# A change to a kernel

A Trainium2 kernel in Tile. Each change is traced through the code before it is run; then its result is given, and at the end why.

## The inputs

From the reference program:

~~~python
D_MODEL = 1024
BATCH = 1
SEQ = 1024
DEPTH = 1
N_META = 16
POOL_WIDTH = D_MODEL // 2
POOL_WINDOWS = (2, 4, 8, 16)
POOL_GROUP = POOL_WIDTH // len(POOL_WINDOWS)
N_HEADS = 8
HEAD_DIM = 64
ATTN_WIDTH = N_HEADS * HEAD_DIM
Q_BLOCK = 128
RMS_EPS = 1e-6
IN_SIZES = (POOL_WIDTH, POOL_WIDTH, ATTN_WIDTH, ATTN_WIDTH, ATTN_WIDTH, ATTN_WIDTH, N_HEADS, D_MODEL, D_MODEL)
N_IN = 2 * POOL_WIDTH + 4 * ATTN_WIDTH + N_HEADS + 2 * D_MODEL
kernel_name = "gated_pool_forgetting_attn_hybrid"
_drawn_inputs = setup_inputs
def setup_inputs(seed: int = 0) -> dict:
    key = jax.random.key(seed)
    ks = jax.random.split(key, 12)
    f0 = sum(IN_SIZES[:6])
    x = jax.random.normal(ks[0], (BATCH, SEQ, D_MODEL), jnp.float32)
    meta_tokens = jax.random.normal(ks[1], (N_META, D_MODEL), jnp.float32)
    norm_g = 1.0 + 0.02 * jax.random.normal(ks[2], (DEPTH, D_MODEL), jnp.float32)
    w_in = jax.random.normal(ks[3], (DEPTH, D_MODEL, N_IN), jnp.float32) * D_MODEL ** -0.5
    w_in = w_in.at[:, :, f0:f0 + N_HEADS].multiply(0.1)
    b_forget = (jnp.linspace(1.0, 6.0, N_HEADS, dtype=jnp.float32)[None, :]
                + 0.1 * jax.random.normal(ks[4], (DEPTH, N_HEADS), jnp.float32))
    pool_w = jax.random.normal(ks[5], (DEPTH, len(POOL_WINDOWS), POOL_GROUP, POOL_GROUP), jnp.float32) * POOL_GROUP ** -0.5
    pool_scale = 1.0 + 0.1 * jax.random.normal(ks[6], (DEPTH, POOL_WIDTH), jnp.float32)
    w_up_pool = jax.random.normal(ks[7], (DEPTH, POOL_WIDTH, D_MODEL), jnp.float32) * POOL_WIDTH ** -0.5
    w_up_attn = jax.random.normal(ks[8], (DEPTH, ATTN_WIDTH, D_MODEL), jnp.float32) * ATTN_WIDTH ** -0.5
    w_out = jax.random.normal(ks[9], (DEPTH, D_MODEL, D_MODEL), jnp.float32) * D_MODEL ** -0.5
    final_norm_g = 1.0 + 0.02 * jax.random.normal(ks[10], (D_MODEL,), jnp.float32)
    return {"x": x, "meta_tokens": meta_tokens, "norm_g": norm_g, "w_in": w_in,
            "b_forget": b_forget, "pool_w": pool_w, "pool_scale": pool_scale,
            "w_up_pool": w_up_pool, "w_up_attn": w_up_attn, "w_out": w_out,
            "final_norm_g": final_norm_g}
def setup_inputs(seed=0):
    import zlib
    import numpy as np
    out = dict(_drawn_inputs(seed))
    spreads = {}
    factors = {'meta_tokens': 5.035, 'norm_g': 6.331, 'final_norm_g': 2.922}
    for name, (base, spread) in spreads.items():
        noise = np.random.default_rng([zlib.crc32(name.encode()), seed]).standard_normal(out[name].shape)
        drawn = base * np.exp(spread * noise) if base else spread * noise
        out[name] = __import__('jax').numpy.asarray(drawn.astype(out[name].dtype))
    for name, factor in factors.items():
        out[name] = (out[name] * factor).astype(out[name].dtype)
    return out
~~~

## The kernel

This version passes the check below. Parts that the changes do not touch are left out, as marked.

~~~python
from contextlib import ExitStack
import concourse.bass as bass
import concourse.tile as tile
from concourse import mybir
from concourse._compat import with_exitstack
from concourse.masks import make_identity
F32 = mybir.dt.float32
F32R = mybir.dt.float32r
AF = mybir.ActivationFunctionType
ALU = mybir.AluOpType
AX = mybir.AxisListType
D = 1024
NM = 16
SEQ = 1024
L = NM + SEQ
KO = D // 128
H = 8
EPS = 1e-6
NEG = -1e30
KB = 128
NB = 9
KS = tuple(min(KB * b, L - KB) for b in range(NB))
OWN = L - KB * (NB - 1)
COL_U, COL_Z, COL_Q, COL_K, COL_V, COL_ZA = 0, 512, 1024, 1536, 2048, 2560
COL_F, COL_GP, COL_GA = 3072, 3080, 4104
PIECES = ((0, 384), (384, 768), (768, 1040))
# ... lines 27 to 34 stand in the diff
TAIL = 900.0
FIRST = 2200.0
NPH = 3
LAG = 2
NRC = 2
EVAC = (((0, 1),), ((0,), (1,)))
WARM = (4, 0)
def r32(ap):
    return ap.bitcast(F32)
def mm_ns(n):
    return max(n * 0.4219, 107.0)
@with_exitstack
def tile_hybrid_block(ctx, tc, x, meta, norm_g, w_in, b_forget, pool_w, pool_scale,
# ... lines 48 to 55 left out
    PS = bass.MemoryType.PSUM
# ... lines 57 to 59 left out
    cst = ctx.enter_context(tc.tile_pool(name="cst", bufs=1))
    HX = ExitStack()
    hp = HX.enter_context(tc.tile_pool(name="hp", bufs=1, side="right"))
    fill_up(cst, "lead")
    wp = ctx.enter_context(tc.tile_pool(name="wp", bufs=2))
    gp = ctx.enter_context(tc.tile_pool(name="gp", bufs=13))
    stg = ctx.enter_context(tc.tile_pool(name="stg", bufs=2))
    sm = ctx.enter_context(tc.tile_pool(name="sm", bufs=2))
    fill_up(sm, "rest")
    A = ExitStack()
    ap_ = A.enter_context(tc.tile_pool(name="ap", bufs=1))
# ... lines 71 to 76 stand in the diff
    ctx.enter_context(tc.manual_schedule(engines={mybir.EngineType.PE}))
    ident = at_.tile([128, 128], F32, name="ident")
    make_identity(nc, ident)
    epsp = cst.tile([128, 1], F32, name="epsp")
    nc.vector.memset(epsp, -0.5)
    mask = at_.tile([KB, KB], F32, name="mask")
    nc.vector.memset(mask, 0.0)
    nc.gpsimd.affine_select(out=mask, in_=mask, pattern=[[1, KB]], compare_op=ALU.is_ge, fill=NEG,
                            base=0, channel_multiplier=-1)
    tail = at_.tile([KB, OWN], F32, name="tail")
    nc.vector.memset(tail, 0.0)
    nc.gpsimd.affine_select(out=tail, in_=tail, pattern=[[1, OWN]], compare_op=ALU.is_ge, fill=NEG,
                            base=KB - OWN, channel_multiplier=-1)
    nc.gpsimd.affine_select(out=tail, in_=tail, pattern=[[0, OWN]], compare_op=ALU.is_ge, fill=NEG,
                            base=OWN - KB, channel_multiplier=1)
    own = at_.tile([KB, 1], F32, name="own")
    nc.vector.memset(own, 1.0)
    nc.gpsimd.affine_select(out=own, in_=own, pattern=[[0, 1]], compare_op=ALU.is_ge, fill=0.0,
                            base=OWN - KB, channel_multiplier=1)
    negc = at_.tile([KB, NB, H], F32, name="negc")
# ... lines 97 to 126 left out
    def split_w(srcs, pool=None, tags=("wh", "wl")):
        raw = wp.tile([128, KO, 128], F32, name="raw")
        k0 = 0
        for s in srcs:
            nc.sync.dma_start(raw[:, k0:k0 + s.shape[1], :], s)
            k0 += s.shape[1]
        hi = (pool or wp).tile([128, KO, 128], F32R, name="whi", tag=tags[0])
        lo = (pool or wp).tile([128, KO, 128], F32R, name="wlo", tag=tags[1])
        for k in range(0, KO, 4):
            nc.scalar.activation(hi[:, k:k + 4], raw[:, k:k + 4], AF.Copy)
        for k in range(0, KO, 2):
            ins = nc.gpsimd.tensor_tensor(lo[:, k:k + 2], raw[:, k:k + 2], r32(hi[:, k:k + 2]), op=ALU.subtract)
        los.append(ins)
        return hi, lo
    def w_chunk(col, **kw):
        return split_w([w_in2[:, :, col:col + 128]], **kw)
    def g_mm3(ps, terms):
        seq = [(lh, rh) for lh, ll, rh, rl in terms] + [(lh, rl) for lh, ll, rh, rl in terms] + \
              [(ll, rh) for lh, ll, rh, rl in terms]
        n = ps.shape[-1]
# ... lines 147 to 155 stand in the diff
        for _ in g:
            pass
    gb = [psG.tile([128, 512], F32, name=f"gb{j}") for j in range(2)]
    junk = gp.tile([128, D], F32, name="junk", tag="g")
    def norm_load(i):
        c0 = i * 128
        n = min(128, L - c0)
        xt = ap_.tile([128, D], F32, name="xt", tag="s", bufs=6)
        nc.sync.dma_start(xt[:n], meta if n < 128 else x2[c0:c0 + n, :])
        return xt
# ... lines 166 to 173 left out
    def norm_t(i0, xt, n, parts=(0, 1)):
        c0 = i0 * 128
        if n < 128:
            both = psT.tile([128, KO, n], F32, name="pt")
# ... lines 178 to 185 left out
        for j in parts:
            if (2 * i0 + j) % 3 == 2:
                pt = psG.tile([128, 4, 128], F32, name="pn")
            else:
                pt = psT.tile([128, 4, 128], F32, name="pt")
            for i in range(4):
                nc.tensor.transpose(pt[:, i, :n], xt[:n, (4 * j + i) * 128:(4 * j + i + 1) * 128], ident[:n, :n])
            h_ = hh4[j][:, :, c0:c0 + n]
            nc.scalar.activation(h_, pt[:, :, :n], AF.Copy)
            last = nc.vector.tensor_tensor(hl4[j][:, :, c0:c0 + n], pt[:, :, :n], r32(h_), op=ALU.subtract)
# ... lines 196 to 202 left out
    def alloc_q(p, zero=True):
        for e in range(2):
            QA[p, e] = gp.tile([128, SEQ], F32R, name="qa", tag="g")
            QL[p, e] = gp.tile([128, SEQ], F32R, name="ql", tag="g")
# ... lines 207 to 211 left out
    def keys_of(t0, t1):
        r = [(0, min(t1, SEQ) - t0, t0 + NM)]
        if t1 > SEQ:
            r.append((SEQ - t0, t1 - t0, 0))
        return [(slice(a, b), slice(d, d + b - a)) for a, b, d in r]
    def q_piece(p, w, c0, c1):
        ps = yield from g_proj(w, c0, c1)
# ... lines 219 to 233 left out
    def k_piece(p, w, t0, t1):
        ps = yield from g_proj(w, t0, t1)
        for group in EVAC[p > 0]:
            for e in group:
                a, o = rows(e)
                for c, d in keys_of(t0, t1):
                    nc.scalar.activation(KA[p, e][a, d], ps[a, c], AF.Copy)
            for e in group:
                a, o = rows(e)
                for c, d in keys_of(t0, t1):
                    nc.vector.tensor_tensor(KA[p, e][o, d], ps[a, c], r32(KA[p, e][a, d]), op=ALU.subtract)
    def v_piece(p, w, t0, t1):
        ps = yield from g_proj(w, t0, t1)
        for c, d in keys_of(t0, t1):
            nc.scalar.activation(VT[p][:, d], ps[:, c], AF.Copy)
    def v_alloc(p):
# ... lines 250 to 256 stand in the diff
                nc.tensor.transpose(pt[:, n], VT[p][:, KS[b]:KS[b] + KB], ident)
                n += 1
                yield 109.0
        for e in range(2):
            n = 0
            for b0, b1 in parts:
                pv = pt[:, n:n + b1 - b0]
                n += b1 - b0
                vh = V[p, e][:, b0:b1, e, :]
                nc.scalar.activation(vh, pv[:, :, e, :], AF.Copy)
                nc.vector.tensor_tensor(V[p, e][:, b0:b1, 1 - e, :], pv[:, :, e, :], r32(vh), op=ALU.subtract)
    def f_q(p):
        w = w_chunk(COL_Q + p * 128)
        alloc_q(p)
        for c0, c1 in HALVES:
            yield from q_piece(p, w, c0, c1)
    def f_k(p):
        w = w_chunk(COL_K + p * 128)
        alloc_k(p)
        for c0, c1 in PIECES:
            yield from k_piece(p, w, c0, c1)
    def f_v(p):
# ... lines 279 to 281 left out
        for c0, c1 in PIECES:
            yield from v_piece(p, w, c0, c1)
            if c0:
                yield from v_blocks(p, {384: (1, 3), 768: (3, 6)}[c0])
    spill, stores, evacs = {}, [], []
    def f_raw(key, col):
        w = w_chunk(col)
        dt = dr.tile([128, SEQ], F32, name=f"sp_{key[0]}{key[1]}")
        spill[key] = dt
        for c0, c1 in HALVES:
            ps = yield from g_proj(w, c0, c1)
            st = stg.tile([128, 512], F32, name="st")
            evacs.append(nc.scalar.activation(st, ps, AF.Copy))
            stores.append(nc.sync.dma_start(dt[:, c0:c1], st))
    def f_u(g):
# ... lines 297 to 299 left out
        for c0, c1 in PIECES:
            ps = yield from g_proj(w, c0, c1)
# ... lines 302 to 305 left out
            stores.append(last)
    class Fill:
        def __init__(self):
            self.must, self.free, self.debt, self.now, self.cur, self.last = [], [], 0.0, 0, None, None
        def add(self, name, g, gate=0, apart=False):
            self.must.append((name, g, gate, apart))
        def add_free(self, g):
            self.free.append(("free", g, 0, False))
        def _step(self):
            if self.cur is None:
                m = self.must[0] if self.must else None
                if m and m[2] <= self.now and not (m[3] and self.last != "free" and self.free):
                    self.cur = self.must.pop(0)
                elif self.free:
                    self.cur = self.free.pop(0)
# ... lines 321 to 327 left out
        def pull(self, ns):
            self.debt += ns
            while self.debt > 0:
# ... lines 331 to 335 left out
        def until(self, *names):
            while any(m[0] in names for m in self.must) or (self.cur is not None and self.cur[0] in names):
                assert self._step() is not None
            self.debt = min(self.debt, 0.0)
        def drain(self):
            while self._step() is not None:
                pass
    F = Fill()
    SM = ExitStack()
    SM.enter_context(tc.manual_schedule())
# ... lines 346 to 359 left out
    def load_raw(col, pool=None, tag="raw", parts=1):
        raw = (pool or wp).tile([128, KO, 128], F32, name="raw", tag=tag)
        for k in range(0, KO, KO // parts):
            nc.sync.dma_start(raw[:, k:k + KO // parts], w_in2[:, k:k + KO // parts, col:col + 128])
        return raw
    def split_hi(raw, pool, tag):
        hi = pool.tile([128, KO, 128], F32R, name="whi", tag=tag)
        nc.scalar.activation(hi, raw, AF.Copy)
        return hi
    def split_lo(raw, hi, pool, tag):
        lo = pool.tile([128, KO, 128], F32R, name="wlo", tag=tag)
        nc.gpsimd.tensor_tensor(lo, raw, r32(hi), op=ALU.subtract)
# ... lines 372 to 384 left out
    wq = [wp.tile([128, KO, 128], F32R, name=n, tag=t) for n, t in (("whi", "wh"), ("wlo", "wl"))]
# ... lines 386 to 392 left out
    hk_ = split_hi(rk, wp, "wh")
    wk = split_lo(rk, hk_, wp, "wl")
# ... lines 395 to 398 left out
    for t0, t1 in ((0, 256), (256, 512), (512, 768), (768, L)):
        todo += [("q", t0, min(t1, SEQ)), ("k", t0, t1), ("v", t0, t1)]
    for n, (kind, t0, t1) in enumerate(todo):
        if n + 4 < 8:
            xts[n + 4] = norm_load(n + 4)
        if kind == "q":
            run(q_piece(0, wq, t0, t1))
        elif kind == "k":
            run(k_piece(0, wk, t0, t1))
        else:
            g = v_piece(0, wv, t0, t1)
# ... lines 410 to 421 left out
        if n == 2:
            zero_q(0)
        if n == 4:
            wf = at_.tile([128, KO, H], F32, name="wf", bufs=1)
            nc.sync.dma_start(wf, w_in2[:, :, COL_F:COL_F + H])
        if n == 8:
            wfs = at_.tile([128, KO, 2 * H], F32R, name="wfs", bufs=1)
            nc.vector.tensor_copy(wfs[:, :, :H], wf)
            nc.vector.tensor_tensor(wfs[:, :, H:], wf, r32(wfs[:, :, :H]), op=ALU.subtract)
# ... lines 431 to 436 stand in the diff
    nc.sync.dma_start(psc, pool_scale[0].rearrange("(g c) -> c g", c=128))
    SM.close()
    def gates():
        fT = gp.tile([16, L], F32, name="fT", tag="g")
        tri = gp.tile([KB, 2, KB], F32, name="tri", tag="g")
        nc.gpsimd.memset(tri, 1.0)
        nc.gpsimd.affine_select(out=tri[:, 0, :], in_=tri[:, 0, :], pattern=[[1, KB]], compare_op=ALU.is_ge,
                                fill=0.0, base=0, channel_multiplier=-1)
        for t0, t1 in PIECES:
            ps = pj.tile([128, 512], F32, name="pj")
            for i in range(2 * KO):
                nc.tensor.matmul(ps[:16, :t1 - t0], wfs[:, i % KO, :], (hh if i < KO else hl)[i % KO][:, t0:t1],
                                 start=(i == 0), stop=(i == 2 * KO - 1))
            for c, d in keys_of(t0, t1):
                nc.vector.tensor_copy(fT[:, d], ps[:16, c])
        F.pull(LATENCY)
        pt = psT.tile([128, 512], F32, name="pt")
        for b in range(NB):
            nc.tensor.transpose(pt[:, b * 16:(b + 1) * 16], fT[:, KS[b]:KS[b] + KB], ident[:16, :16])
        fz = sm.tile([KB, 384], F32, name="fz", bufs=1)
        z, lf, u, d, one = [fz[:, n * NB * H:(n + 1) * NB * H].rearrange("p (b h) -> p b h", h=H) for n in range(5)]
        car = at_.tile([KB, NB, H], F32, name="car", bufs=1)
        pv = pt[:, :NB * 16].rearrange("p (b j h) -> p b j h", j=2, h=H)
        bb = bfb[:, None, :].to_broadcast([KB, NB, H])
# ... lines 461 to 477 left out
        F.pull(8 * LATENCY)
        pc = psT.tile([128, 512], F32, name="pt")
        lff = lf.rearrange("p b h -> p (b h)")
        nc.tensor.matmul(pc[:KB, :NB * H], tri[:, 0, :], lff, start=True, stop=True)
        nc.tensor.matmul(pc[:KB, 128:128 + NB * H], tri[:, 1, :], lff, start=True, stop=True)
        nc.vector.memset(car[:, 0, :], 0.0)
        for b in range(1, NB):
            nc.vector.tensor_tensor(car[:, b, :], car[:, b - 1, :], pc[:KB, 128 + (b - 1) * H:128 + b * H], op=ALU.add)
        nc.vector.tensor_tensor(negc, car, pc[:KB, :NB * H].rearrange("p (b h) -> p b h", h=H), op=ALU.add)
        F.pull(LATENCY)
    pw = wp.tile([128, KO, 128], F32, name="raw")[:, :4]
# ... lines 489 to 495 left out
    for p in range(4):
        for n in ("y", "y2"):
            spill[n, p] = dr.tile([128, SEQ], F32, name=f"sp_{n}{p}")
# ... lines 499 to 503 left out
    for j in range(4, 8):
        spill["ga", j] = dr.tile([128, SEQ], F32, name=f"sp_ga{j}")
# ... lines 506 to 510 left out
    def rows_of(t):
        return t.rearrange("(k p) c -> p k c", p=128)
# ... lines 513 to 517 left out
    def add(dst, src):
        d, r = [t.rearrange("r c -> (r c)").rearrange("(p m) -> p m", m=2048) for t in (dst, src)]
        behind(nc.gpsimd.dma_start(d, r, accum_op=ALU.add, max_dma_last_dim=8192), trs[-1])
    trs = []
    def put_h(n):
        put(rows_of(HS[n]), hblock(hh4, n))
        put(rows_of(HS["l" + n]), hblock(hl4, n))
# ... lines 525 to 561 left out
    def gsrc(n, q):
        if n in (2, 3, 5, 6):
            return GSRC[n][:, {"a": 0, "b": 256, "g": 512}[q]:][:, :256]
        return GSRC[n][1] if q == "g" else GSRC[n][0][:, 256 * (q == "b"):][:, :256]
    HSRC = [None, None, HS["B"], HS["A"], HS["C"], HS["X"], HS["22"]]
    class Unit:
        def __init__(self, p, e, half):
            self.p, self.e, self.half = p, e, half
            self.q0 = 512 * half
            self.t0 = NM + self.q0
            self.nb = 5 if half == 0 else NB
            self.kb = [KB] * self.nb
            self.c0 = [max(0, b * KB - self.t0) for b in range(self.nb)]
            self.S, self.P = [], {}
# ... lines 576 to 586 stand in the diff
            ka, qa, ql = KA[p, e], QA[p, e], QL[p, e]
            d1 = max(0, min(512, b * KB + KB - t0))
            own_keys = b == NB - 1
            if b == 0:
                self.m = psT.tile([KB, 512], F32, name="pt")
            m = self.m
            if b % 2 == 0:
# ... lines 594 to 600 stand in the diff
            nb_ = negc[:kb, b, h:h + 1]
            f0 = max(d1, c0)
            if d1 > c0:
                j = t0 + c0 - b * KB
                mk = tail if own_keys else mask[:, j:j + d1 - c0]
                nc.vector.scalar_tensor_tensor(s[:kb, c0:d1], ps[:kb, c0:d1], nb_, mk, op0=ALU.add, op1=ALU.add)
            if f0 < 512:
                nc.scalar.activation(s[:kb, f0:], ps[:kb, f0:], AF.Identity, bias=nb_)
            S0 = self.S[0]
            if b == 0:
                nc.scalar.activation(m, S0, AF.Copy)
            else:
                nc.vector.tensor_tensor(m[:kb, c0:], m[:kb, c0:], s[:kb, c0:], op=ALU.max)
        def maxes(self, extra=0.0, hook=None):
            F.pull(LM1 + extra)
            mt = ap_.tile([KB, 512], F32, name="mt")
# ... lines 617 to 628 left out
            self.pm = psT.tile([128, 512], F32, name="pt")
            nc.vector.transpose(self.pm, mx[:, :, None].to_broadcast([128, 16, 32]))
            F.pull(LM2)
        def soft(self, b):
            kb, c0 = self.kb[b], self.c0[b]
            s = self.S[b]
            if b == 0:
                self.po = psO.tile([128, 512], F32, name="po")
                self.acc = ap_.tile([KB, 512], F32, name="acc", bufs=2)
            nc.vector.tensor_tensor(s[:kb, c0:], s[:kb, c0:], self.pm[:kb, c0:], op=ALU.subtract)
            exps.append(nc.scalar.activation(s[:kb, c0:], s[:kb, c0:], AF.Exp))
            ph = ap_.tile([128, 512], F32R, name="ph", bufs=NPH)
            pl = ap_.tile([128, 512], F32R, name="pl", bufs=NPH)
            nc.scalar.activation(ph[:kb, c0:], s[:kb, c0:], AF.Copy)
            dves.append(nc.vector.tensor_tensor(pl[:kb, c0:], s[:kb, c0:], r32(ph[:kb, c0:]), op=ALU.subtract))
            self.P[b] = (ph, pl)
            acc, S0 = self.acc, self.S[0]
            if b == 1:
                if c0:
                    nc.gpsimd.tensor_copy(acc[:, :c0], S0[:, :c0])
                accs.append(nc.gpsimd.tensor_tensor(acc[:, c0:], S0[:, c0:], s[:, c0:], op=ALU.add))
            elif b > 1:
                accs.append(nc.gpsimd.tensor_tensor(acc[:kb, c0:], acc[:kb, c0:], s[:kb, c0:], op=ALU.add))
            if b >= LAG:
                self.av(b - LAG)
        def av(self, b):
            kb, c0 = self.kb[b], self.c0[b]
            v = V[self.p, self.e][:kb, b].rearrange("p j d -> p (j d)")
            for i, r in enumerate(self.P.pop(b)):
# ... lines 658 to 671 left out
    def merged(a, c):
        out_ = []
        for lst in (a, c):
            tot = sum(s[0] for s in lst) or 1
            acc = 0.0
            for s in lst:
                out_.append(((acc + 0.5 * s[0]) / tot, s))
                acc += s[0]
        for _, (w, dve, pe, f) in sorted(out_, key=lambda t: t[0]):
            f()
            F.pull(max(0.0, PACE * dve - pe))
    cols = {"gp": COL_GP, "ga": COL_GA, "za": COL_ZA, "zp": COL_Z}
    raws = [(n, j) for n, c in (("gp", 8), ("ga", 4)) for j in range(c)]
    for g in (3, 2, 1, 0):
        F.add_free(f_u(g))
    for key in raws:
        F.add_free(f_raw(key, cols[key[0]] + 128 * key[1]))
# ... lines 689 to 695 stand in the diff
    gates()
    run(v_blocks(0, (6, 9), (0, 1)))
    def sums_at(i, tr):
        trs.append(tr)
        sums_of(i)
        if i % 4 == 1 and i > 1:
            add_y(i // 4 - 1)
    units = [Unit(p, e, half) for p in range(4) for e in range(2) for half in range(2)]
    merged(list(units[0].a_steps()), [])
    units[0].maxes(FIRST)
    for i, u in enumerate(units):
        nxt = units[i + 1] if i + 1 < 16 else None
        F.now = i
        if nxt is not None and nxt.p != u.p:
            F.until(f"q{nxt.p}", f"k{nxt.p}")
        merged(list(nxt.a_steps()) if nxt else [], list(u.c_steps()))
        for b in range(u.nb - LAG, u.nb):
            F.pull(TAIL)
            u.av(b)
        if i == 1:
            after(nc.scalar.activation(pwh, pw, AF.Copy), exps[-1])
            nc.gpsimd.tensor_tensor(pwl, pw, r32(pwh), op=ALU.subtract)
# ... lines 718 to 724 stand in the diff
        if i == 14:
            g_w0 = [[gp.tile([128, 2, 512], F32R, name="gw0", tag="g") for _ in range(2)] for _ in range(2)]
            for k in range(2):
                after(nc.scalar.activation(g_w0[0][k], g_raw0[k], AF.Copy), exps[-1])
                for c in range(0, 2):
                    for h0 in (0, 256):
                        after(nc.gpsimd.tensor_tensor(g_w0[1][k][:, c, h0:h0 + 256], g_raw0[k][:, c, h0:h0 + 256],
                                                      r32(g_w0[0][k][:, c, h0:h0 + 256]), op=ALU.subtract), accs[-1])
        if nxt is not None and nxt.p != u.p:
            F.until(f"v{nxt.p}")
            pair_fill(nxt.p + 1)
    F.drain()
    last_dve = dves[-1]
    A.close()
    P_.close()
    bp = ctx.enter_context(tc.tile_pool(name="bp", bufs=1, reuse_waits="tile"))
    p8 = ctx.enter_context(tc.tile_pool(name="p8", bufs=3, space=PS, reuse_waits="tile"))
    def btile(name, dt=F32, tag="b"):
# ... lines 743 to 749 stand in the diff
        yh = hq.tile([128, SEQ], F32R, name="yh", tag="w")
        yl = hq.tile([128, SEQ], F32R, name="yl", tag="w")
        plh, pll = chains[g][1:]
        for c0, c1 in HALVES:
            ps = p8.tile([128, 512], F32, name="pj")
            run(g_mm3(ps, [(pwh[:, g], pwl[:, g], plh[:, c0:c1], pll[:, c0:c1])]))
            nc.vector.scalar_tensor_tensor(zp[g][:, c0:c1], ps, psc[:, g:g + 1], zp[g][:, c0:c1],
                                           op0=ALU.mult, op1=ALU.mult)
            nc.scalar.activation(yh[:, c0:c1], zp[g][:, c0:c1], AF.Copy)
            if g > 1:
                pool_tt(yl[:, c0:c1], zp[g][:, c0:c1], r32(yh[:, c0:c1]), ALU.subtract)
            else:
                nc.vector.tensor_tensor(yl[:, c0:c1], zp[g][:, c0:c1], r32(yh[:, c0:c1]), op=ALU.subtract)
        ypl[g] = (yh, yl)
    def attn_in(p):
        y = gp.tile([128, SEQ], F32, name="y", tag="g")
        nc.sync.dma_start(y, spill["y", p])
        Y[p] = y
    RC = {}
    def rc_in(p):
        RC[p] = rc = gp.tile([128, SEQ], F32, name="rc", tag="g")
        for e in range(2):
            rw = recs.rearrange("(h c) r -> h (c r)", h=H)[4 * e + p:4 * e + p + 1]
            nc.sync.dma_start(rc[rows(e)[0]], rw.to_broadcast([64, SEQ]))
    def attn_norm(p):
        nc.vector.tensor_tensor(Y[p], Y[p], RC[p], op=ALU.mult)
    def attn_out(p):
        nc.vector.tensor_tensor(Y[p], Y[p], za[p], op=ALU.mult)
        yh = hq.tile([128, SEQ], F32R, name="yah", tag="h")
        yl = hq.tile([128, SEQ], F32R, name="yal", tag="h")
        nc.scalar.activation(yh, Y[p], AF.Copy)
        nc.vector.tensor_tensor(yl, Y[p], r32(yh), op=ALU.subtract)
        ya.append((yh, yl))
    def pool_chain(g):
# ... lines 784 to 789 left out
        while step < win:
# ... lines 791 to 797 left out
            yield
        nc.vector.scalar_tensor_tensor(u[:, NM:], s[:, NM:], 1.0 / win, u[:, NM:], op0=ALU.mult, op1=ALU.subtract)
        chains[g] = [u]
        yield
    def pool_split(g):
        u = chains[g][0]
        plh, pll = [gp.tile([128, SEQ], F32R, name=n, tag="g") for n in ("plh", "pll")]
        nc.scalar.activation(plh, u[:, NM:], AF.Copy)
        nc.vector.tensor_tensor(pll, u[:, NM:], r32(plh), op=ALU.subtract)
        chains[g] += [plh, pll]
# ... lines 808 to 811 left out
    def acc_in(k):
        nc.sync.dma_start(zp[k % 2].rearrange("p (u c) -> p u c", u=2), accd[:, 2 * k:2 * k + 2])
    def acc_sum(k):
        at = zp[2 + k % 2]
        sall = XE[1][:, 0, :256].rearrange("p (u j) -> p u j", j=16)
        nc.vector.transpose(at, zp[k % 2])
        nc.vector.tensor_reduce(sall[:, 2 * k:2 * k + 2].rearrange("p u j -> p (u j)"),
                                at.rearrange("p (j b) -> p j b", b=32), axis=AX.X, op=ALU.add)
        if k + 2 < 8:
            acc_in(k + 2)
        if k == 7:
            nc.sync.dma_start(sums.rearrange("u p j -> p u j"), sall)
    def sums_in():
        for p in range(4):
            nc.sync.dma_start(lall[32 * p:32 * p + 32],
                              sums[4 * p:4 * p + 4].rearrange("u (a r) j -> r u a j", r=32))
    def sums_out():
        nc.vector.tensor_reduce(rall.rearrange("p (u j) -> p u j", u=4), lall.rearrange("p u a j -> p u j a"),
                                axis=AX.X, op=ALU.add)
        nc.vector.reciprocal(rall, rall)
        nc.vector.transpose(fin[:, 320:], rall)
        nc.sync.dma_start(recs.rearrange("(b p) r -> p b r", p=128), rect)
    chains, ya, zp, za = {}, [], {}, {}
# ... lines 835 to 843 stand in the diff
            nc.sync.dma_start(raw_h[n][k], rows_of(HSRC[n])[:, 2 * k:2 * k + 2])
    def w_split(e):
        n, i = e
        raw = raw_w[n, "aabbgg"[i]][:, :, 128 * (i % 2):][:, :, :128]
        op = bp.tile([128, 2, 4, 128], F32R, name="gw", tag="y", bufs=6)
        op_w[e] = op
        nc.scalar.activation(op[:, 0], raw, AF.Copy)
        if splits[0] % 3 == 2:
            nc.vector.tensor_tensor(op[:, 1], raw, r32(op[:, 0]), op=ALU.subtract)
        else:
            for k in (0, 2):
                nc.gpsimd.tensor_tensor(op[:, 1, k:k + 2], raw[:, k:k + 2], r32(op[:, 0, k:k + 2]), op=ALU.subtract)
        splits[0] += 1
    splits = [0]
    def h_split(n):
        op_h[n] = [[hq.tile([128, 2, 512], F32R, name="gh", tag="h") for _ in range(2)] for _ in range(2)]
        hi, lo = op_h[n]
        for k in range(2):
            nc.scalar.activation(hi[k], raw_h[n][k], AF.Copy, scale=-1.0 if n == 2 else 1.0)
        for k in range(2):
            if n == 2:
                nc.vector.scalar_tensor_tensor(lo[k], raw_h[n][k], -1.0, r32(hi[k]), op0=ALU.mult, op1=ALU.subtract)
            else:
                nc.vector.tensor_tensor(lo[k], raw_h[n][k], r32(hi[k]), op=ALU.subtract)
    def stat(n, i, p, k):
# ... lines 869 to 875 stand in the diff
    onto, banks = {}, [0]
    def g_prod(e):
        n, i = e
        if i < 4 and n in (0, 2, 5, 6):
            ps = ga_[i]
        else:
            ps = gb_[banks[0] % 4]
            banks[0] += 1
        onto[e] = ps
        m, fresh = 0, i > 3 or n not in (2, 5, 6)
        for p, q in ((0, 0), (0, 1), (1, 0)):
            for k in range(4):
                nc.tensor.matmul(ps, stat(n, i, p, k), op_h[n][q][k // 2][:, k % 2],
                                 start=fresh and m == 0, stop=m == 11, skip_group_check=True)
                m += 1
    def keep(dst, ps):
        evacs.append(nc.scalar.activation(dst, ps, AF.Copy))
    def silu(z, ps, scale=1.0):
# ... lines 894 to 900 stand in the diff
        while later:
            nc.sync.dma_start(*later.pop(0))
    def stage():
        return stg.tile([128, 512], F32, name="st")
    def evict(e):
        n, i = e
        ps = onto[e]
        if i < 4:
            if n == 0:
                keep(za[i][:, T0_], ps)
            elif n == 1:
                plus_(za[i][:, T0_], ps)
            elif n == 2:
                keep(zp[i][:, T0_], ps)
            elif n == 3:
                keep(zp[i][:, T1_], ps)
# ... lines 917 to 926 stand in the diff
        x, r = [t[:, i - 4] for t in XE]
        if n == 0:
            keep(x, ps)
        elif n in (1, 6):
            st = stage()
            plus_(st, ps, x)
            g_store(i, T0_ if n == 1 else T1_, st)
        elif n == 2:
            plus_(x, ps)
        elif n == 3:
            keep(r, ps)
        elif n == 4:
# ... lines 939 to 941 left out
            g_store(i + 2, T0_, st)
        else:
            plus_(x, ps)
            pool_tt(r, r, x, ALU.add)
            g_store(i + 2, T1_, r)
    for i in range(4):
        za[i], zp[i] = btile("za"), btile("zp")
    XE = [bp.tile([128, 2, 512], F32, name=n, tag="xe", bufs=2) for n in ("gx", "ge")]
    U = {}
    def u_in(g):
# ... lines 952 to 962 stand in the diff
    M2 = ExitStack()
    M2.enter_context(tc.manual_schedule())
    halves = {}
    def split_next(e):
# ... lines 967 to 981 stand in the diff
    c2_, c1_ = pool_chain(2), pool_chain(1)
    hq = None
    before = {
# ... lines 985 to 1018 stand in the diff
        split_next(e)
    for x, e in enumerate(order[:38]):
        if x == 0:
            g_prod(order[0])
            g_prod(order[1])
        if 4 <= x + AH < 42:
            split_next(order[x + AH])
        if x + 2 < 38:
# ... lines 1027 to 1032 stand in the diff
            g_flush()
        for f in extra.get(e, ()):
            f()
    G, gt, muls = {}, {}, []
    def up_weights(j, a):
        raw = wp.tile([128, 4, 128], F32, name="rawu", tag="raw")
        nc.sync.dma_start(raw, (wup_p, wup_a)[a][:, :, j * 128:(j + 1) * 128])
        wh = wp.tile([128, 4, 128], F32R, name="whu", tag="wh")
        wl = wp.tile([128, 4, 128], F32R, name="wlu", tag="wl")
        last = nc.scalar.activation(wh, raw, AF.Copy)
        nc.vector.tensor_tensor(wl, raw, r32(wh), op=ALU.subtract)
# ... lines 1044 to 1048 left out
    def up(j, a, ws, sg_, prev=None):
# ... lines 1050 to 1054 left out
            after(ins, prev)
        if a:
            G[j] = gp.tile([128, SEQ], F32, name="G", tag="g")
        for c0, c1 in HALVES:
            ps = bank()
            run(g_mm3(ps, [(wh[:, k, :], wl[:, k, :], y[k][0][:, c0:c1], y[k][1][:, c0:c1])
                           for k in ((0, 1, 2, 3) if a else (3, 2, 1, 0))]))
            muls.append(nc.vector.tensor_tensor(sg_[:, c0:c1], ps, sg_[:, c0:c1], op=ALU.mult))
            if a:
                nc.vector.tensor_tensor(G[j][:, c0:c1], sg_[:, c0:c1], gt[j][:, c0:c1], op=ALU.add)
# ... lines 1065 to 1070 stand in the diff
        g_prod((6, i))
        evict((6, i + 1) if n else (6, 5))
        if n < 2:
            rows_[n, 0] = gate_row(n, 0)
    g_flush()
    evict((6, 0))
    ws[1, 0] = up_weights(1, 0)
    M2.close()
    W = {}
    T_ = (slice(0, 512), slice(512, 1024))
    WSRC = [WB["11"], WB["21"], TD[2], TD[1], TD[3], WB["22"], TD[4]]
    def w_load(n, h):
        tag, bufs = ("xe", 2) if (2 * n + h) % 8 > 5 else ("y", 6)
# ... lines 1084 to 1087 left out
    def operand(tag):
        return [[hq.tile([128, 2, 512], F32R, name="op" + tag, tag=tag) for _ in range(2)] for _ in range(2)]
# ... lines 1090 to 1114 left out
    for n, s in enumerate(steps):
# ... lines 1116 to 1119 left out
        up(*s, ws.pop(s), rows_.pop(s), nxt)
# ... lines 1121 to 1133 left out
                    split_op(opA, k, side(G, k, "11"))
                    split_op(opB, k, wk(0, k))
            if j == 5:
                s_second(0)
            if 4 < j < 7:
                s_second(j - 4)
    fgb = gp.tile([128, D], F32, name="fgb", tag="g")
    nc.scalar.dma_start(fgb, bass.AP(tensor=final_g.tensor, offset=final_g.offset, ap=[[0, 128], [1, D]]))
    xr = {}
    for r in (0, 4, 1, 5, 2, 6, 3, 7):
# ... lines 1144 to 1150 stand in the diff
        n = 0
        for p, q in ((0, 0), (0, 1), (1, 0)):
            for k in range(4):
                nc.tensor.matmul(ps, pick(A_, k, p)[:, i * 128:(i + 1) * 128], pick(B_, k, q)[:, c0:c1],
                                 start=start and n == 0, stop=n == 11, skip_group_check=True)
                n += 1
    def plus(r, c0, ps):
        part = xr[r][:, c0:c0 + ps.shape[-1]]
        if c0 < 512:
            return part, nc.vector.tensor_tensor(part, ps, part, op=ALU.add)
        return part, nc.vector.tensor_tensor(part, part, ps, op=ALU.subtract)
    def gain(r, c0, c1, eng):
        tt(xr[r][:, c0:c1], xr[r][:, c0:c1], fgb[:, c0:c1], ALU.mult, eng)
    def arrive(r, c0, ps):
        part, add = plus(r, c0, ps)
# ... lines 1166 to 1172 left out
        marks.append((add, nc.scalar.activation(sq[:, :ps.shape[-1]], part, AF.Square, scale=D ** -0.5,
# ... lines 1174 to 1179 left out
    def store(r, c):
        o, t = wp.tile([128, D], F32, name="o", tag=("wh", "wl")[r % 2]), tots[r]
# ... lines 1182 to 1209 left out
        ps = ba if n in (0, 2, 4, 6) else bb_
# ... lines 1211 to 1241 left out
def kernel(**inputs):
# ... lines 1243 to 1249 left out
    for name in _INS:
        a = _np.ascontiguousarray(inputs[name])
        arrays[f"in_{name}_dram"] = a
        args.append(nc.dram_tensor(f"in_{name}_dram", a.shape, _mybir.dt.from_np(a.dtype), kind="ExternalInput").ap())
    for i, (shape, dtype) in enumerate(_OUTS):
        dt = _mybir.dt.from_np(_np.dtype(dtype))
        args.append(nc.dram_tensor(f"out_{i}_dram", shape, dt, kind="ExternalOutput").ap())
# ... lines 1257 to 1261 left out
~~~

## The check

Each version is built for the chip and then run in the instruction-level simulator with its race detector on. The run must end, and the outputs must be finite and agree with the reference within bounds. A version can fail by a data race, a semaphore race, a deadlock, NaN or inf, wrong values, a read of memory that it has not written, or a refusal by the build. The simulator fills memory that was never written with NaN and refuses most reads of bytes that still belong to an earlier tile. Tile gives a tile its slot at its first write; tiles of one tag take their slots in the order in which the code first writes them, while other ready work may be reordered; a deadlock over slots is found when the kernel is built.

## Change 1, to the kernel above

~~~diff
--- before.py
+++ after.py
@@ -27,8 +27,8 @@
 HROW = 1088
 PADS = {"lead": 32, "rest": 0}
 HALVES = ((0, 512), (512, 1024))
-PJ, PT = 3, 2
-PACE = 1.0
+PJ, PT = 2, 2
+PACE = 1.08
 LATENCY = 1800.0
 LAT2 = 1600.0
 LM1, LM2 = 1400.0, 1800.0
@@ -71,6 +71,7 @@
     at_ = A.enter_context(tc.tile_pool(name="at", bufs=1))
     dr = ctx.enter_context(tc.tile_pool(name="dr", bufs=1, space=bass.MemoryType.DRAM))
     pj = ctx.enter_context(tc.tile_pool(name="pj", bufs=PJ, space=PS))
+    pk = ctx.enter_context(tc.tile_pool(name="pk", bufs=1, space=PS))
     psT = ctx.enter_context(tc.tile_pool(name="psT", bufs=PT, space=PS))
     G_, P_ = ExitStack(), ExitStack()
     psG = G_.enter_context(tc.tile_pool(name="psG", bufs=1, space=PS))
@@ -147,9 +148,17 @@
         for i, (a, b) in enumerate(seq):
             nc.tensor.matmul(ps, a, b, start=(i == 0), stop=(i == len(seq) - 1))
             yield mm_ns(n)
+    turn, spare = [0], [True]
+    def third(pool, name):
+        turn[0] += 1
+        if turn[0] % 3 == 0:
+            return pk.tile([128, 512], F32, name="pj")
+        return pool.tile([128, 512], F32, name=name)
+    def fill_bank():
+        return third(pj, "pj") if spare[0] else pj.tile([128, 512], F32, name="pj")
     def g_proj(w, t0, t1):
         wh, wl = w
-        ps = pj.tile([128, 512], F32, name="pj")[:, :t1 - t0]
+        ps = fill_bank()[:, :t1 - t0]
         yield from g_mm3(ps, [(wh[:, k, :], wl[:, k, :], hh[k][:, t0:t1], hl[k][:, t0:t1]) for k in range(KO)])
         return ps
     def run(g):
@@ -250,7 +259,7 @@
         for e in range(2):
             V[p, e] = ap_.tile([KB, NB, 2, 64], F32R, name="V", bufs=3)
     def v_blocks(p, *parts):
-        pt = pj.tile([128, 4, 2, 64], F32, name="pj")
+        pt = fill_bank().rearrange("p (n e d) -> p n e d", e=2, d=64)
         n = 0
         for b0, b1 in parts:
             for b in range(b0, b1):
@@ -431,6 +440,7 @@
         if n in (4, 7, 10):
             run(v_blocks(0, (max(1, 2 * (n // 3) - 2), 2 * (n // 3))))
     G_.close()
+    spare[0] = False
     psS = P_.enter_context(tc.tile_pool(name="psS", bufs=2, space=PS, reuse_waits="tile"))
     psO = P_.enter_context(tc.tile_pool(name="psO", bufs=1, space=PS, reuse_waits="tile"))
     nc.sync.dma_start(bfb, bass.AP(tensor=b_forget.tensor, offset=b_forget.offset, ap=[[0, 128], [1, H]]))
@@ -576,11 +586,11 @@
         def a_steps(self):
             for b in range(self.nb):
                 w = 512 - self.c0[b]
-                yield w, 1.05 * w + 165 + 300 * (b * KB + KB > self.t0), 2 * mm_ns(w), (lambda b=b: self.qk(b))
+                yield w, 0.8 * w + 110 + 250 * (b * KB + KB > self.t0), 2 * mm_ns(w), (lambda b=b: self.qk(b))
         def c_steps(self):
             for b in range(self.nb):
                 w = 512 - self.c0[b]
-                yield w, 2.6 * w + 376, 2 * mm_ns(w), (lambda b=b: self.soft(b))
+                yield w, 2.8 * w + 390, 2 * mm_ns(w), (lambda b=b: self.soft(b))
         def qk(self, b):
             p, e, q0, t0, kb, c0 = self.p, self.e, self.q0, self.t0, self.kb[b], self.c0[b]
             h = 2 * p + e
@@ -594,7 +604,7 @@
                 self.st = ap_.tile([KB, 2, 512], F32, name="S", tag="s", bufs=6)
             s = self.st[:, b % 2, :]
             self.S.append(s)
-            ps = psS.tile([128, 512], F32, name="ps")
+            ps = third(psS, "ps")
             k0 = KS[b]
             nc.tensor.matmul(ps[:kb, c0:], ka[:, k0:k0 + kb], qa[:, q0 + c0:q0 + 512], start=True, stop=False)
             nc.tensor.matmul(ps[:kb, c0:], ka[:, k0:k0 + kb], ql[:, q0 + c0:q0 + 512], start=False, stop=True)
@@ -689,7 +699,7 @@
     def pair_fill(p):
         if p < 4:
             F.add(f"q{p}", f_q(p))
-            F.add(f"k{p}", f_k(p))
+            F.add(f"k{p}", f_k(p), apart=True)
             F.add(f"v{p}", f_v(p), 4 * p - 2)
             F.add(f"v{p}", v_blocks(p, (6, 9), (0, 1)), 4 * p - 2, apart=True)
     pair_fill(1)
@@ -718,7 +728,7 @@
         if nxt is not None:
             nxt.maxes(hook=lambda tr: sums_at(i, tr))
         u.finish()
-        if i == 13:
+        if i == 12:
             g_raw0 = [gp.tile([128, 2, 512], F32, name="graw", tag="g") for _ in range(2)]
             for k in range(2):
                 put(g_raw0[k], rows_of(GSRC[0][0])[:, 2 * k:2 * k + 2])
@@ -743,7 +753,7 @@
         return bp.tile([128, SEQ], dt, name=name, tag=tag, bufs=8)
     def bank():
         cnt[0] += 1
-        return (pj if cnt[0] % 2 else p8).tile([128, 512], F32, name="pj")
+        return ((pj, p8, pj, p8, pk, p8)[cnt[0] % 6]).tile([128, 512], F32, name="pj")
     cnt = [0]
     ypl = {}
     def pool_mm(g):
@@ -835,9 +845,13 @@
     raw_h, op_h, op_w, raw_w = {}, {}, {}, {}
     for n in range(2):
         op_h[n] = [[d[n][:, 2 * k:2 * k + 2, :512] for k in range(2)] for d in (hh4, hl4)]
-    def pair_in(n, q):
-        raw_w[n, q] = wp.tile([128, 4, 256], F32, name="graw", tag="raw")
-        nc.sync.dma_start(raw_w[n, q], rows_of(gsrc(n, q)))
+    room, homes = ["raw", "raw"], {}
+    def pairs_in():
+        while pairs and room:
+            e = pairs.pop(0)
+            homes[e] = tag = room.pop(0)
+            raw_w[e] = (wp if tag == "raw" else hq).tile([128, 4, 256], F32, name="graw", tag=tag)
+            nc.sync.dma_start(raw_w[e], rows_of(gsrc(*e)))
     def h_in(n):
         raw_h[n] = [wp.tile([128, 2, 512], F32, name="hraw", tag=t) for t in ("wh", "wl")]
         for k in range(2):
@@ -869,7 +883,7 @@
         if n == 0 and i < 4:
             return g_w0[p][k // 2][:, k % 2, i * 128:(i + 1) * 128]
         return op_w[n, i][:, p, k]
-    ga_ = [pool.tile([128, 512], F32, name=n) for pool, n in ((pj, "pj"), (pj, "pj"), (pj, "pj"), (psT, "pt"))]
+    ga_ = [pool.tile([128, 512], F32, name=n) for pool, n in ((pj, "pj"), (pj, "pj"), (pk, "pj"), (psT, "pt"))]
     gb_ = [pool.tile([128, 512], F32, name=n) for pool, n in ((p8, "pj"), (p8, "pj"), (p8, "pj"), (psT, "pt"))]
     T0_, T1_ = slice(0, 512), slice(512, 1024)
     order = [(n, i) for n in range(7) for i in {5: (3, 2, 1, 0, 4, 5), 6: (4, 5, 3, 2, 1, 0)}.get(n, range(6))]
@@ -894,7 +908,14 @@
         evacs.append(nc.scalar.activation(z, ps, AF.Silu, scale=scale))
     def plus_(dst, ps, a=None):
         return nc.vector.tensor_tensor(dst, ps, dst if a is None else a, op=ALU.add)
-    later = []
+    later, due, clock = [], [], [0]
+    def defer(k, f):
+        due.append((clock[0] + k, f))
+    def run_due(x):
+        clock[0] = x
+        for d in [d for d in due if d[0] <= x]:
+            due.remove(d)
+            d[1]()
     def g_store(j, half, src):
         later.append((spill["ga", j][:, half], src))
     def g_flush():
@@ -917,10 +938,10 @@
             elif n == 4:
                 plus_(zp[i][:, T0_], ps)
                 pool_tt(zp[i][:, T0_], zp[i][:, T0_], zp[i][:, T1_], ALU.add)
-                silu(zp[i][:, T0_], zp[i][:, T0_], -1.0)
+                defer(3, lambda: silu(zp[i][:, T0_], zp[i][:, T0_], -1.0))
             elif n == 5:
                 plus_(zp[i][:, T1_], ps)
-                silu(zp[i][:, T1_], zp[i][:, T1_], -1.0)
+                defer(1, lambda: silu(zp[i][:, T1_], zp[i][:, T1_], -1.0))
             else:
                 silu(za[i][:, T1_], ps)
             return
@@ -952,11 +973,10 @@
         U[g] = gp.tile([128, L], F32, name="u", tag="g")
         nc.sync.dma_start(U[g], spill["u", g])
     pairs = [(0, "g")] + [(n, q) for n in range(1, 7) for q in {5: "bag", 6: "gba"}.get(n, "abg")]
-    pair_in(*pairs.pop(0))
+    pairs_in()
     u_in(3)
     acc_in(0)
     acc_in(1)
-    pair_in(*pairs.pop(0))
     h_in(2)
     u_in(2)
     run(pool_chain(3))
@@ -967,15 +987,17 @@
         w_split(e)
         q = e[0], "aabbgg"[e[1]]
         halves[q] = halves.get(q, 0) + 1
-        if halves[q] == 2 and pairs:
-            pair_in(*pairs.pop(0))
+        if halves[q] == 2:
+            room.append(homes[q])
+            pairs_in()
     c0_ = pool_chain(0)
     def open_hq():
         nonlocal hq
         HX.close()
         hq = ctx.enter_context(tc.tile_pool(name="hq", bufs=8, side="right", reuse_waits="tile"))
     def pad_hq():
-        hq.tile([128, SEQ], F32, name="wpad", tag="w")
+        room.extend(("w", "w"))
+        pairs_in()
         hq.tile([128, SEQ], F32, name="pad", bufs=1)
     def steps_of(g):
         return lambda: next(g, None)
@@ -985,34 +1007,37 @@
         (1, 3): [open_hq, lambda: h_split(2), lambda: h_in(4), lambda: pad_hq()],
     }
     extra = {
-        (0, 0): [lambda: acc_sum(0), lambda: u_in(1)],
-        (0, 1): [lambda: acc_sum(1), lambda: h_in(3)],
-        (0, 2): [lambda: acc_sum(2), lambda: u_in(0)],
-        (0, 3): [lambda: acc_sum(3)],
+        (0, 0): [steps_of(c2_), lambda: u_in(1)],
+        (0, 1): [steps_of(c2_), lambda: acc_sum(0), lambda: h_in(3)],
+        (0, 2): [lambda: acc_sum(1), lambda: u_in(0)],
+        (0, 3): [lambda: acc_sum(2)],
+        (0, 4): [lambda: acc_sum(3)],
         (0, 5): [lambda: acc_sum(4)],
         (1, 1): [lambda: acc_sum(5), lambda: attn_in(0)],
-        (1, 4): [lambda: acc_sum(6), lambda: attn_in(1)],
-        (1, 5): [lambda: acc_sum(7), sums_in],
-        (2, 0): [lambda: h_split(3), lambda: h_in(5), lambda: attn_in(2)],
-        (2, 1): [steps_of(c2_), lambda: attn_in(3)],
-        (2, 2): [steps_of(c2_), sums_out],
-        (2, 3): [steps_of(c2_)],
-        (2, 4): [steps_of(c2_)],
-        (2, 5): [steps_of(c1_), lambda: rc_in(0), lambda: rc_in(1)],
-        (3, 0): [steps_of(c1_)],
+        (1, 4): [lambda: acc_sum(6)],
+        (1, 5): [lambda: acc_sum(7), lambda: attn_in(1)],
+        (2, 0): [lambda: h_split(3), lambda: h_in(5), sums_in],
+        (2, 1): [steps_of(c2_), lambda: attn_in(2)],
+        (2, 2): [steps_of(c2_), steps_of(c1_)],
+        (2, 3): [steps_of(c1_), sums_out],
+        (2, 4): [steps_of(c1_), lambda: attn_in(3)],
+        (2, 5): [lambda: rc_in(0), lambda: rc_in(1)],
+        (3, 0): [steps_of(c0_)],
         (3, 1): [lambda: h_split(4), lambda: h_in(6)],
-        (3, 2): [steps_of(c1_), steps_of(c0_)],
-        (3, 3): [steps_of(c0_), lambda: pool_split(3)],
+        (3, 2): [steps_of(c0_)],
+        (3, 3): [lambda: pool_split(3)],
         (3, 4): [lambda: attn_norm(0)],
         (3, 5): [lambda: pool_split(2)],
         (4, 1): [lambda: h_split(5)],
+        (4, 2): [lambda: rc_in(2)],
         (4, 3): [lambda: pool_split(1)],
-        (4, 4): [lambda: rc_in(2)],
-        (5, 3): [lambda: h_split(6), lambda: attn_norm(1), lambda: rc_in(3)],
+        (4, 5): [lambda: attn_norm(1), lambda: rc_in(3)],
+        (5, 3): [lambda: h_split(6)],
         (5, 2): [lambda: attn_norm(2)],
-        (5, 1): [lambda: attn_norm(3), lambda: silu(za[0][:, T0_], za[0][:, T0_])],
-        (5, 0): [lambda: pool_split(0), lambda: silu(za[1][:, T0_], za[1][:, T0_])],
-        (5, 4): [lambda: silu(za[2][:, T0_], za[2][:, T0_]), lambda: silu(za[3][:, T0_], za[3][:, T0_])],
+        (5, 1): [lambda: attn_norm(3)],
+        (5, 0): [lambda: pool_split(0), lambda: silu(za[0][:, T0_], za[0][:, T0_])],
+        (5, 4): [lambda: silu(za[1][:, T0_], za[1][:, T0_]), lambda: silu(za[2][:, T0_], za[2][:, T0_])],
+        (6, 4): [lambda: silu(za[3][:, T0_], za[3][:, T0_])],
     }
     AH = 4
     for e in order[4:AH]:
@@ -1027,6 +1052,7 @@
             g_prod(order[x + 2])
         for f in before.get(e, ()):
             f()
+        run_due(x)
         if x:
             evict(order[x - 1])
         if x % 3 == 2:
@@ -1065,6 +1091,7 @@
         if not a:
             gt[j] = sg_
     ws, rows_ = {}, {}
+    run_due(99)
     ws[0, 0] = up_weights(0, 0)
     for n, i in enumerate((3, 2, 1, 0)):
         pool_mm(i)
@@ -1144,7 +1171,7 @@
         xr[r] = btile("xr")
         nc.sync.dma_start(xr[r], x2[r * 128:(r + 1) * 128, :])
     bk = [pool.tile([128, 512], F32, name=n) for pool, n in
-          ((pj, "pj"), (pj, "pj"), (pj, "pj"), (psT, "pt"), (p8, "pj"), (p8, "pj"), (p8, "pj"), (psT, "pt"))]
+          ((pj, "pj"), (pj, "pj"), (pk, "pj"), (psT, "pt"), (p8, "pj"), (p8, "pj"), (p8, "pj"), (psT, "pt"))]
     ba, bb_ = bk[:4], bk[4:]
     sss, tots, cnts, marks = {}, {}, {}, []
     def prod(ps, A_, B_, i, start, c0=0, c1=512):
~~~

### Trace

1. The hunks in order.
- `PJ` goes 3 to 2, and `PACE` to 1.08.
- New PSUM pool `pk`, one bank.
- `third`, `fill_bank` and `turn` send every third tile to `pk`, in `g_proj` and `v_blocks`. `spare[0] = False` later moves that share to `qk`.
- Step weights in `a_steps` and `c_steps` change. `k{p}` gets `apart=True`. `g_raw0` loads at unit 12.
- `bank()` cycles over `pj`, `p8`, `pk`. `ga_` and `bk` take one bank from `pk`.
- `pairs_in`, `room` and `homes` replace `pair_in`, with two pairs in `hq` tag `w`.
- `defer` and `run_due` delay the `zp` silu calls.
- The `extra` table moves `acc_sum`, pool chain steps, `attn_in`, `rc_in`, `attn_norm` and silu. Of these the pool chain steps, `attn_in`, `rc_in` and `attn_norm` touch `gp` tag `g`, with `bufs=13`.

2. PSUM total. The first phase has pj 2, pk 1, psT 2, and psG with `gb0`, `gb1`, `pn` 3, which makes 8 banks. After `G_.close()` psS 2 and psO 1 replace psG, again 8. After `P_.close()` p8 takes 3, again 8. The Trainium skill gives PSUM 8 banks per partition, so the space closes.

3. Does `v_blocks` keep its shape? `fill_bank().rearrange("p (n e d) -> p n e d", e=2, d=64)` on 512 columns gives n=4, the old `[128, 4, 2, 64]`. `pt[:, n]` is 128 columns as before. It closes.

4. Can `qk` block on `pk`? Its score tile is read by the DVE add or ACT Identity in the same `qk` call, before the next tile from `pk` three calls later. Fill tiles no longer use `pk` once `spare[0]` is False. The sort key in `merged` uses only `s[0] = w`, which is unchanged, so qk/soft order stays. The changed weights alter only the pulls. Closed.

5. `apart=True` on `k1`: after `q1`, `last` is not "free", so `f_u(3)` runs and then `k1`. Generators finish one at a time, and `until` keeps stepping. No visible cycle. `g_raw0` at unit 12 adds two `g` tiles one unit earlier; the definition of `GSRC[0]` is in left-out lines.

6. `pairs_in`. First call: (0,g) and (1,a) in tag raw. Splits at x=0,1 finish (0,g) and load (1,b); x=3 loads (1,g), x=5 (2,a), x=7 (2,b), x=9 (2,g). At (1,3), x=9, `pad_hq` adds two `w` places, so (3,a) and (3,b) load there after `open_hq`. Loading order equals splitting order, for n=5 "bag" against i = 3,2,1,0,4,5 and for n=6 "gba" against 4,5,3,2,1,0. A tag returns to `room` only after both halves are split. The tile is 4 KiB, the size of the removed `wpad`. Closed.

7. `defer`: does the lambda catch a wrong `i`? `n, i = e` is local to each `evict` call, so each closure has its own. (4,0) is order[24], evicted at x=25, due at 28; (5,0) is order[33], evicted at 34, due at 35. All run inside the loop to x=37, and `run_due(99)` catches any rest before `pool_mm` reads `zp`. Closed.

8. Chain steps: c2 at (0,0), (0,1), (2,1), (2,2) is 4 (window 8: three doublings and the final step). c1 has 3, c0 has 2. All end before their `pool_split`. `acc_sum(7)` at (1,5) precedes the first `keep(zp...)` of n=2, and `sums_in`, `sums_out`, `rc_in(0)` stay in that order. Closed.

9. Tag `g` occupancy after the moves. `u_in`, `attn_in`, `rc_in` and `pool_split` all allocate from `gp` tag `g`. Just after (3,5):
- `U[1]` and `U[0]`, not yet split: 2.
- `plh`, `pll` for g=3 and g=2, read only by `pool_mm` after the loop: 4.
- `Y[0]` to `Y[3]`, read by `attn_out`, which needs `za` values that n=6 finishes: 4.
- `RC[1]`: 1. `RC[0]` went with `attn_norm(0)` at (3,4).
The total is 11. `U[3]` and `U[2]` went with their splits.

10. Old order from there: (4,3) `pool_split(1)` adds 2 and reaches 13, then `U[1]` goes, 12. (4,4) `rc_in(2)` gives 13. (5,3) `attn_norm(1)` then `rc_in(3)` stays at 13. (5,2) and (5,1) free two, and (5,0) `pool_split(0)` reaches 13 again. The old code touches exactly 13 and never exceeds it, which agrees with `bufs=13`.

11. New order: `(4, 2): [lambda: rc_in(2)]` comes first, 12. Then (4,3) `pool_split(1)`: `nc.scalar.activation(plh, u[:, NM:], AF.Copy)` takes slot 13. `nc.vector.tensor_tensor(pll, u[:, NM:], r32(plh), ...)` needs a 14th. `U[1]` cannot go earlier, since this same instruction reads it.

12. Can another release come first? The next is `RC[1]`, freed by `attn_norm(1)`, now at (4,5). It is a DVE multiply issued after the `pll` subtract on DVE. `M2.enter_context(tc.manual_schedule())` with no engine list covers this loop, so DVE keeps code order, and the Trainium skill states that the VectorE queue is strict FIFO. The multiply stands behind the instruction that waits for it. The other tiles free later still: `RC[2]` at (5,2), `U[0]` at (5,0), `plh`/`pll` in `pool_mm`, `Y` in `attn_out`. No hidden chain temporary is needed for the count; any still live would only raise it.

13. Remaining places: `bank()` with cnt 1 to 6 gives p8, pj, p8, pk, p8, pj, each read by the multiply in `up` before reuse. `bk` takes pj 2, pk 1, p8 3, psT 2. These close.

14. Weighing: data order, shapes, PSUM space and the pair places close. The slot demand on tag `g` at (4,3) is 14 against 13, with the sole next release behind the waiting instruction on DVE. It does not depend on timing. The forecast is a slot deadlock found at the build.

Verdict before the run: it deadlocks (chance of passing: 6 in 100).

### Result

The version deadlocked.

~~~text
DeadlockException: Deadlock detected!
Tile pll_5893 (needed by I-5895, InstTensorTensor from kernel.py::816) is waiting for a slot of tag 'g' of pool 'gp' (bufs=13); all of that tag's slots are held by plh_5760, plh_5800, plh_5892, pll_5761, pll_5801, rc_5671, rc_5868, u_5275, u_5323, y_5427, y_5527, y_5583, y_5648.
Tile graw_5919 (needed by I-5920, InstDMACopy from kernel.py::854) is waiting for a slot of tag 'raw' of pool 'wp' (bufs=2); all of that tag's slots are held by graw_5745, graw_5875.
If the tiles on a line above must be live at the same time, raise bufs= for their tag or give some of them another tag.
  line 1284, in kernel: with _tile.TileContext(nc) as tc:
~~~

## Trying a fix

Steps 9 to 12 of the trace found this fault. In the message `pll_5893` is the 14th `g` tile at (4, 3), and `rc_5868` is `RC[2]` from the moved `rc_in(2)`. `graw_5919` likely follows: a DVE share of `w_split` stands behind I-5895. Restoring `rc_in(2)` to (4, 4) puts it after the release of `U[1]`.

~~~diff
--- before.py
+++ after.py
@@ -1030,6 +1030,6 @@
         (3, 5): [lambda: pool_split(2)],
         (4, 1): [lambda: h_split(5)],
-        (4, 2): [lambda: rc_in(2)],
         (4, 3): [lambda: pool_split(1)],
+        (4, 4): [lambda: rc_in(2)],
         (4, 5): [lambda: attn_norm(1), lambda: rc_in(3)],
         (5, 3): [lambda: h_split(6)],
~~~

`pool_split(1)` now takes tag `g` from 11 to 13, and `U[1]` then leaves 12. `rc_in(2)` gives 13, `attn_norm(1)` 12 and `rc_in(3)` 13. The next two norms leave 11, so `pool_split(0)` fits at 13. The `raw` wait should go with the DVE block. Nothing is allocated anew. The remaining risk is a fault hidden until now, in left-out aliases such as `lall` or in the PSUM reuse; it weighs less than the exact count. Chance of passing: 87 in 100.

The patched version passed the check.

The pass confirms that the old place of `rc_in(2)`, behind `pool_split(1)`, removes both waits; the patched version was not run on a chip. It cures the fault for the check and gives up the earlier load of `RC[2]`, one moved entry of the change. The `graw` reading rests on the printed `w_split`, where every third split subtracts on DVE, and on `split_next`, which gives a place back only after both halves of its pair are split; it fits the pass. No other printed place needs mending. The change's other hunks were not tested alone.

## Why change 1 failed

Tag `g` of `gp` has `bufs=13`, so once all 13 slots are held a tile can take one only if a release that does not wait for its first write leaves one free. Under `M2.enter_context(tc.manual_schedule())` VectorE keeps the order of the code, so a release behind the waiting subtract cannot help it. Before the change, the table split first, which released `U[1]`, and only then loaded `RC[2]`.

On a chip. The build stops while the instructions are being ordered, so no program exists and nothing reaches a chip.

The trace in hindsight. The forecast was right, by the true cause, and steps 9 to 12 decided it. Step 5 leaned on left-out `Fill` and `GSRC` lines. Step 12's reading of the argument-free `manual_schedule()` was an inference about the builder, which the deadlock bears out. The patched version keeps `apart=True`, `pairs_in`, `defer`, `pk` and the new `bank()`, so the check accepts the hunks that steps 2 to 8 and 13 went through. The trace did not foresee the second waiting line, on tag `raw`, but that wait went with the first.

To carry over. When a table of steps under a manual schedule is reordered, recount the live tiles of each full tag at every moved allocation and at the later allocations of that tag, and check that the release each needs does not stand behind the instruction that waits for the slot, either in one engine's order or through a dependency.
